# A change to a kernel

A Trainium2 kernel in raw Bass. Each change is traced through the code before it is run; then its result is given, and at the end why.

## The inputs

From the reference program:

~~~python
D_MODEL = 1024
BATCH = 1
SEQ = 512
DEPTH = 2
DEC_BATCH = 8
DEC_SEQ = 8
PAST_LEN = 2048
PAGE_SIZE = 128
N_MIXERS = 2
N_MLSTM = (DEPTH + 1) // 2
N_SWA = DEPTH // 2
MLSTM_HEADS = 4
MLSTM_DV = D_MODEL // MLSTM_HEADS
MLSTM_DK = MLSTM_DV // 2
MLSTM_CHUNK = 64
SWA_HEAD_DIM = 64
SWA_HEADS = D_MODEL // SWA_HEAD_DIM
SWA_KV_HEADS = 4
SWA_GROUP = SWA_HEADS // SWA_KV_HEADS
WINDOW = 128
ROT_DIM = SWA_HEAD_DIM // 4
ROPE_THETA = 500000.0
D_FF = 2816
CONV_W = 3
EPS = 1e-6
kernel_name = 'hybrid_mlstm_swa_convglu_step'
_drawn_inputs = setup_inputs
def setup_inputs(seed: int = 0) -> dict:
    key = jax.random.key(seed)
    ks = jax.random.split(key, 24)
    f32 = jnp.float32
    nrm = lambda k, shape, s: jax.random.normal(k, shape, f32) * s
    w_buf = min(WINDOW, PAST_LEN)
    mlstm_in_width = 2 * MLSTM_HEADS * MLSTM_DK + 2 * MLSTM_HEADS * MLSTM_DV + 2 * MLSTM_HEADS
    swa_in_width = (SWA_HEADS + 2 * SWA_KV_HEADS) * SWA_HEAD_DIM
    b_gates = jnp.concatenate([
        nrm(ks[0], (N_MLSTM, MLSTM_HEADS), 0.1),
        3.0 + nrm(ks[1], (N_MLSTM, MLSTM_HEADS), 0.1)], axis=-1)
    return {
        'x_prompt': nrm(ks[2], (BATCH, SEQ, D_MODEL), 1.0),
        'x_sample': nrm(ks[3], (DEC_BATCH, DEC_SEQ, D_MODEL), 1.0),
        'state_mlstm_C': nrm(ks[4], (N_MLSTM, DEC_BATCH, MLSTM_HEADS, MLSTM_DK, MLSTM_DV), 0.1),
        'state_mlstm_n': nrm(ks[5], (N_MLSTM, DEC_BATCH, MLSTM_HEADS, MLSTM_DK), 0.5),
        'state_mlstm_m': nrm(ks[6], (N_MLSTM, DEC_BATCH, MLSTM_HEADS), 1.0),
        'cache_swa_k': nrm(ks[7], (N_SWA, DEC_BATCH, w_buf, SWA_KV_HEADS, SWA_HEAD_DIM), 1.0),
        'cache_swa_v': nrm(ks[8], (N_SWA, DEC_BATCH, w_buf, SWA_KV_HEADS, SWA_HEAD_DIM), 1.0),
        'state_ffn_conv': nrm(ks[9], (DEPTH, DEC_BATCH, CONV_W - 1, D_FF), 1.0),
        'norm_mix': 1.0 + nrm(ks[10], (DEPTH, D_MODEL), 0.02),
        'norm_ffn': 1.0 + nrm(ks[11], (DEPTH, D_MODEL), 0.02),
        'w_mlstm_in': nrm(ks[12], (N_MLSTM, D_MODEL, mlstm_in_width), D_MODEL ** -0.5),
        'b_mlstm_gates': b_gates,
        'mlstm_head_norm': 1.0 + nrm(ks[13], (N_MLSTM, MLSTM_HEADS * MLSTM_DV), 0.02),
        'w_mlstm_out': nrm(ks[14], (N_MLSTM, MLSTM_HEADS * MLSTM_DV, D_MODEL), (MLSTM_HEADS * MLSTM_DV) ** -0.5),
        'w_swa_qkv': nrm(ks[15], (N_SWA, D_MODEL, swa_in_width), D_MODEL ** -0.5),
        'swa_q_norm': 1.0 + nrm(ks[16], (N_SWA, SWA_HEAD_DIM), 0.02),
        'swa_k_norm': 1.0 + nrm(ks[17], (N_SWA, SWA_HEAD_DIM), 0.02),
        'swa_sinks': nrm(ks[18], (N_SWA, SWA_HEADS), 0.5),
        'w_swa_out': nrm(ks[19], (N_SWA, SWA_HEADS * SWA_HEAD_DIM, D_MODEL), (SWA_HEADS * SWA_HEAD_DIM) ** -0.5),
        'w_ffn_up': nrm(ks[20], (DEPTH, D_MODEL, 2 * D_FF), D_MODEL ** -0.5),
        'ffn_conv_w': nrm(ks[21], (DEPTH, CONV_W, D_FF), CONV_W ** -0.5),
        'ffn_conv_b': nrm(ks[22], (DEPTH, D_FF), 0.02),
        'w_ffn_down': nrm(ks[23], (DEPTH, D_FF, D_MODEL), D_FF ** -0.5),
    }
def setup_inputs(seed=0):
    import zlib
    import numpy as np
    out = dict(_drawn_inputs(seed))
    spreads = {}
    factors = {'mlstm_head_norm': 4.544,
     'swa_q_norm': 8.0,
     'swa_k_norm': 2.834,
     'swa_sinks': 64.0,
     'ffn_conv_b': 4.068}
    for name, (base, spread) in spreads.items():
        noise = np.random.default_rng([zlib.crc32(name.encode()), seed]).standard_normal(out[name].shape)
        drawn = base * np.exp(spread * noise) if base else spread * noise
        out[name] = __import__('jax').numpy.asarray(drawn.astype(out[name].dtype))
    for name, factor in factors.items():
        out[name] = (out[name] * factor).astype(out[name].dtype)
    return out
~~~

## The kernel

This version passes the check below. Parts that the changes do not touch are left out, as marked.

~~~python
import concourse.bass as bass
from concourse import mybir
from contextlib import ExitStack
D = 1024
SEQ = 512
NB, TB = 8, 8
NS = NB * TB
T = SEQ + NS
HALF = T // 2
KD = D // 128
FF = 2816
KF = FF // 128
TT = 5
ROWS = [128, 128, 128, 128, NS]
MH, DK, DV = 4, 128, 256
AH, KVH, HD = 16, 4, 64
WIN = 128
PAST = 2048
EPS = 1e-6
WSCALE = 64.0
NEG = -1.0e30
KEYS = WIN + NS
RING = 4
GC = 2 + SEQ + NB * (2 + TB)
CC = GC - 2
NCO = 2 + NB * 2
SEGS = [("qk", 8), ("v", 8), ("o", 8), ("mout", 8), ("up0", 44), ("down0", 32),
        ("qkv", 12), ("sout", 8), ("up1", 44), ("down1", 32)]
SEG0 = {}
_n = 0
for _name, _count in SEGS:
    SEG0[_name] = _n
    _n += _count
UNITS = _n
DOWN_K = [6, 6, 5, 5]
CONST = [("ident", 128), ("ones", 128), ("eps", 1), ("sel", 4 * 128), ("cmask", 128), ("bmask", NS), ("blk", NB),
# ... lines 37 to 39 left out
COFF = {}
# ... lines 41 to 44 left out
NCONST = _n
NKEPT = COFF["pmask"][0]
NMASK = COFF["keep"][0] - NKEPT
NFIRST = COFF["sel"][0]
def build(nc, I, O):
    f32, f16, bf16 = mybir.dt.float32, mybir.dt.float16, mybir.dt.bfloat16
    ALU, ACT, AX = mybir.AluOpType, mybir.ActivationFunctionType, mybir.AxisListType
    ctx = ExitStack()
    with ctx:
        ctx.enter_context(nc.allow_non_contiguous_dma(reason="small state vectors"))
        def sb(name, shape, dt=f32, into=ctx):
            return into.enter_context(nc.sbuf_tensor(name, shape, dt))
        def sem(name):
            return ctx.enter_context(nc.semaphore(name))
        C = sb("C", [128, NKEPT])
        ident16 = sb("ident16", [128, 128], bf16)
        mask16 = sb("mask16", [128, 256 + NB * KEYS], bf16)
        xT = sb("xT", [128, KD, T])
# ... lines 63 to 74 left out
        def const(name, rows=128):
            a, b = COFF[name]
            return C[0:rows, a:b]
        ident, ones, eps = const("ident"), const("ones"), const("eps")
        ph = ExitStack()
# ... lines 80 to 84 left out
        ph = ExitStack()
# ... lines 86 to 95 left out
        R = sb("R", [4, 2 * SEQ + 3 * NS], into=ph)
# ... lines 97 to 103 left out
        FG = sb("FG", [4, T], into=early)
        GL = sb("GL", [4, T], into=early)
        GA2 = sb("GA2", [4, T], into=early)
        GM = sb("GM", [4, T], into=early)
        LI = sb("LI", [4, T], into=early)
        GB = sb("GB", [4, T], into=early)
        WS = sb("WS", [4, T], into=early)
# ... lines 111 to 126 left out
        ph = ExitStack()
# ... lines 128 to 140 left out
        P = sb("P", [128, 2, 1024], into=ph)
        masks = P[:, :, :].rearrange("p a b -> p (a b)")[:, 0:NMASK]
        PT = sb("PT", [128, 2, 2, 512], into=ph)
        st = sb("st", [128, 2, 6, 4], into=ph)
        ph.close()
        ph = ExitStack()
        hH = sb("hH", [128, KF, T], f16, into=ph)
        hL = sb("hL", [128, KF, T], f16, into=ph)
        G = sb("G", [128, 2, GC], into=ph)
        acc = sb("acc", [128, 2, GC], into=ph)
        h32 = sb("h32", [128, 2, T], into=ph)
        crow = sb("crow", [NCO, 2, FF], into=ph)
        ph.close()
        ph = ExitStack()
        ytok = sb("ytok", [128, TT, D], into=ph)
        ph.close()
        PS = ctx.enter_context(nc.psum_tensor("PS", [128, 8, 512], f32))
        def pair(p):
            return PS[:, 2 * p:2 * p + 2, 0:HALF]
        def halves(ap):
            return ap.rearrange("p (a b) -> p a b", a=2)
        dI, dC, dMask = sem("dI"), sem("dC"), sem("dMask")
        dX = [sem(f"dX{tt}") for tt in range(TT)]
        dRows, dGate, dMisc = sem("dRows"), sem("dGate"), sem("dMisc")
        staged = [sem(f"staged{i}") for i in range(RING)]
        hi_ready, lo_ready, unit_used = sem("hi_ready"), sem("lo_ready"), sem("unit_used")
        x_tr = sem("x_tr")
        par_tr, par_in = sem("par_tr"), sem("par_in")
        masks_in = sem("masks_in")
        out_done = sem("out_done")
        chA, chV, chP = sem("act_chain"), sem("dve_chain"), sem("pool_chain")
        chains = {"A": 0, "V": 0, "P": 0}
        def link(which, eng, ins):
            s = {"A": chA, "V": chV, "P": chP}[which]
            chains[which] += 1
            ins.then_inc(s, 1)
            eng.wait_ge(s, chains[which])
        nrm = [{s: sem(f"norm{i}_{s}") for s in ("ps", "rs", "tmp", "hi", "lo")} for i in range(4)]
        free = {s: sem(s + "_free") for s in ("qk", "v", "o", "mout", "qkv", "sout", "down0", "down1")}
        tile_done = {s: sem(s + "_tile_done") for s in ("v", "qkv")}
        gsem = {s: sem("gate_" + s) for s in ("w_hi", "w_lo", "ps", "in", "softplus", "scans", "rows", "tr", "cols", "m_out", "kt", "kw", "kts")}
        hsem = {s: sem("head_" + s) for s in ("s", "e1", "e1b", "dt", "e", "w", "kwm", "num", "cp", "cpi", "cs",
# ... lines 183 to 190 left out
        res = {s: (sem(s + "_res_x"), sem(s + "_res_sq")) for s in ("mout", "sout", "down0", "down1")}
        ctr, cin = sem("conv_out_tr"), sem("conv_out_in")
        ytr, yA, yV = sem("y_tr"), sem("y_in_act"), sem("y_in_dve")
# ... lines 194 to 197 left out
        def unit(name, i, u):
            n0 = SEG0[name]
            return n0 + 4 * i + u, u % RING, n0 // RING + i + u // RING
        def ahead(n):
            return n[0] + RING, n[1], n[2] + 1
        def split_act(act, n):
            num, slot, turn = n
            act.wait_ge(staged[slot], (turn + 1) * 16)
            if not (isinstance(num, int) and num < RING):
                act.wait_ge(unit_used, num - (RING - 1))
            nc.scalar.activation(wH[:, slot, :], stage[:, slot, :], ACT.Copy, scale=WSCALE).then_inc(hi_ready, 1)
        def split_dve(dve, n):
            num, slot, turn = n
            dve.wait_ge(hi_ready, num + 1)
            nc.vector.scalar_tensor_tensor(out=wL[:, slot, :], in0=stage[:, slot, :], scalar=WSCALE,
                                           in1=wH[:, slot, :], op0=ALU.mult,
                                           op1=ALU.subtract).then_inc(lo_ready, 1)
        THREE = [(0, 0), (0, 1), (1, 0)]
        def fm_unit(pe, n, ks, xs, out, first, last, k_wait=None):
            num, slot, _ = n
            pe.wait_ge(lo_ready, num + 1)
            w = (wH, wL)
            for j, k in enumerate(ks):
                if k_wait is not None:
                    k_wait(k)
                for a, b in THREE:
                    for hf in range(2):
                        m = nc.tensor.matmul(out[:, hf, :], w[a][:, slot, 128 * j:128 * (j + 1)],
                                             xs[b][:, k, HALF * hf:HALF * (hf + 1)],
                                             start=(first and j == 0 and (a, b) == THREE[0]),
                                             stop=(last and j == len(ks) - 1 and (a, b) == THREE[2]))
            m.then_inc(unit_used, 1)
        def pe_fm_seg(pe, name, ready, bank_wait=None):
            with pe.Fori(0, 2) as i:
                for u in range(4):
                    if bank_wait is not None:
                        bank_wait(u)
                    pe.wait_ge(free[name], 4 * i + u + 1)
                    fm_unit(pe, unit(name, i, u), range(KD), (hnH, hnL), pair(u), True, True,
                            k_wait=ready if u == 0 else None)
# ... lines 238 to 259 left out
        def tm_done(eng, name, c, tt):
            if tt < TT - 1:
                eng.wait_ge(tile_done[name], (TT - 1) * c + tt + 1)
            else:
                eng.wait_ge(unit_used, SEG0[name] + 4 * c + 4)
        def pe_norm(pe, i, summed, count):
            pe.wait_ge(summed, count)
            for hf in range(2):
                m = nc.tensor.matmul(PS[:, 6 + hf, 0:HALF], ones, sqsum[:, HALF * hf:HALF * (hf + 1)],
                                     start=True, stop=True)
            m.then_inc(nrm[i]["ps"], 1)
        def act_norm(act, i):
            act.preload_act_table_set("natural_log_exp_and_others")
            act.wait_ge(nrm[i]["ps"], 1)
            link("A", act, nc.scalar.activation(halves(rstd[:, :]), pair(3), ACT.Ln, bias=eps, scale=1.0 / D))
            nc.scalar.activation(rstd[:, :], rstd[:, :], ACT.Exp, scale=-0.5).then_inc(nrm[i]["rs"], 1)
            for k in range(KD):
                act.wait_ge(nrm[i]["tmp"], k + 1)
                nc.scalar.activation(hnH[:, k, :], ntmp[:, k % 2, :], ACT.Copy).then_inc(nrm[i]["hi"], 1)
        def dve_norm(dve, i, row):
            dve.wait_ge(nrm[i]["rs"], 1)
            def low(k):
                dve.wait_ge(nrm[i]["hi"], k + 1)
                nc.vector.tensor_tensor(hnL[:, k, :], ntmp[:, k % 2, :], hnH[:, k, :],
                                        ALU.subtract).then_inc(nrm[i]["lo"], 1)
            for k in range(KD):
                if k >= 2:
                    dve.wait_ge(nrm[i]["lo"], k - 1)
                nc.vector.scalar_tensor_tensor(out=ntmp[:, k % 2, :], in0=xT[:, k, :], scalar=pd[:, k, row:row + 1],
                                               in1=rstd[:, :], op0=ALU.mult,
                                               op1=ALU.mult).then_inc(nrm[i]["tmp"], 1)
                if k:
                    low(k - 1)
            low(KD - 1)
        def residual(dve, name, m, p):
            sx, ss = res[name]
            nc.vector.scalar_tensor_tensor(out=halves(xT[:, m, :]), in0=pair(p), scalar=1.0 / WSCALE,
                                           in1=halves(xT[:, m, :]), op0=ALU.mult, op1=ALU.add).then_inc(sx, 1)
            dve.wait_ge(sx, m + 1)
            nc.vector.tensor_tensor(sq[:, :], xT[:, m, :], xT[:, m, :], ALU.mult).then_inc(free[name], 1)
            dve.wait_ge(free[name], m + 1 + (4 if name in ("mout", "sout") else 2))
            nc.vector.tensor_tensor(sqsum[:, :], sqsum[:, :], sq[:, :], ALU.add).then_inc(ss, 1)
            dve.wait_ge(ss, m + 1)
        def dve_fm_res(dve, name):
            link("V", dve, nc.vector.memset(sqsum[:, :], 0.0))
            with dve.Fori(0, 2) as it:
                for u in range(4):
                    n = unit(name, it, u)
                    dve.wait_ge(unit_used, n[0] + 1)
                    residual(dve, name, 4 * it + u, u)
                    split_dve(dve, ahead(n))
        def act_splits(act, name, iters):
            with act.Fori(0, iters) as it:
                for u in range(4):
                    split_act(act, ahead(unit(name, it, u)))
        def pe_ffn(pe, L):
            up, down, f = f"up{L}", f"down{L}", ff[L]
            with pe.Fori(0, KF // 2) as i:
                for s in range(2):
                    pe.wait_ge(f["gate"], 2 * i + s + 1)
                    fm_unit(pe, unit(up, i, 2 * s), range(KD), (hnH, hnL), pair(2 * s), True, True,
                            k_wait=(lambda k: pe.wait_ge(nrm[2 * L + 1]["lo"], k + 1)) if s == 0 else None)
                    pe.wait_ge(f["h32"], 2 * i + s + 1)
                    fm_unit(pe, unit(up, i, 2 * s + 1), range(KD), (hnH, hnL), pair(2 * s + 1), True, True)
            pe.wait_ge(f["h32"], 2 + KF - 1)
            def two(i, name=down):
                for s in range(2):
                    pe.wait_ge(free[name], 2 * i + s + 1)
                    k0 = 0
                    for u in range(4):
                        n = SEG0[name] + 8 * i + 4 * s + u, u, None
                        fm_unit(pe, n, range(k0, k0 + DOWN_K[u]), (hH, hL), pair(s), u == 0, u == 3,
                                k_wait=(lambda k: pe.wait_ge(f["hL"], k + 3)) if s == 0 else None)
                        k0 += DOWN_K[u]
            with pe.Fori(0, 3) as i:
                two(i)
            if L == 1:
                for g in range(2 * KF // 4):
                    if g >= 4:
                        pe.wait_ge(cin, g - 3)
                    pe.wait_ge(f["tail"], KF)
                    for q in range(4):
                        lay, t = divmod(4 * g + q, KF)
                        m = nc.tensor.transpose(PS[0:NCO, 4 + g % 4, 128 * q:128 * (q + 1)],
                                                convO[:, lay, t, :], ident)
                    m.then_inc(ctr, 1)
            two(3)
        def act_ffn(act, L):
            up, down, f = f"up{L}", f"down{L}", ff[L]
            act.preload_act_table(ACT.Gelu)
            with act.Fori(0, KF // 2) as i:
                for s in range(2):
                    t = 2 * i + s
                    ng, nu = unit(up, i, 2 * s), unit(up, i, 2 * s + 1)
                    act.wait_ge(f["hist"], t + 1)
                    act.wait_ge(unit_used, ng[0] + 1)
                    ps = pair(2 * s)
                    nc.scalar.activation(G[:, s, 2:2 + HALF], ps[:, 0, :], ACT.Copy, scale=1.0 / WSCALE)
                    nc.scalar.activation(G[:, s, 2 + HALF:2 + SEQ], ps[:, 1, 0:SEQ - HALF], ACT.Copy,
                                         scale=1.0 / WSCALE)
                    nc.scalar.activation(
                        G[:, s, 2 + SEQ:GC].rearrange("p (b c) -> p b c", c=2 + TB)[:, :, 2:2 + TB],
                        ps[:, 1, SEQ - HALF:HALF].rearrange("p (b c) -> p b c", c=TB), ACT.Copy,
                        scale=1.0 / WSCALE).then_inc(f["gate"], 1)
                    act.wait_ge(f["gate"], t + 3)
                    nc.scalar.activation(acc[:, s, 0:CC], G[:, s, 2:GC], ACT.Identity, bias=pff[:, t, 38 + L:39 + L],
                                         scale=pff[:, t, 32 + 3 * L + 2:33 + 3 * L + 2]).then_inc(f["acc"], 1)
                    split_act(act, ahead(ng))
                    act.wait_ge(f["conv"], t + 3)
                    nc.scalar.activation(acc[:, s, 0:CC], acc[:, s, 0:CC], ACT.Gelu).then_inc(f["gelu"], 1)
                    split_act(act, ahead(nu))
                    act.wait_ge(f["h32"], t + 3)
                    nc.scalar.activation(hH[:, t, :], h32[:, s, :], ACT.Copy).then_inc(f["hH"], 1)
            with act.Fori(0, 3) as i:
                for u in range(8):
                    split_act(act, (SEG0[down] + 8 * i + u + RING, u % 4, (SEG0[down] + u) // 4 + 2 * i + 1))
            if L == 1:
                for g in range(2 * KF // 4):
                    act.wait_ge(ctr, g + 1)
                    nc.scalar.activation(crow[:, :, :].rearrange("p a b -> p (a b)")[:, 512 * g:512 * (g + 1)],
                                         PS[0:NCO, 4 + g % 4, :], ACT.Copy).then_inc(cin, 1)
                for u in range(4):
                    split_act(act, (SEG0[down] + 24 + u + RING, u, (SEG0[down] + 24) // 4 + 1))
            else:
                for u in range(8):
                    split_act(act, (SEG0[down] + 24 + u + RING, u % 4, (SEG0[down] + 24 + u) // 4 + 1))
        def dve_ffn(dve, L):
            up, down, f = f"up{L}", f"down{L}", ff[L]
            with dve.Fori(0, KF // 2) as i:
                for s in range(2):
                    t = 2 * i + s
                    ng, nu = unit(up, i, 2 * s), unit(up, i, 2 * s + 1)
                    dve.wait_ge(f["acc"], t + 1)
                    nc.vector.scalar_tensor_tensor(
                        out=acc[:, s, 0:CC], in0=G[:, s, 0:CC], scalar=pff[:, t, 32 + 3 * L:33 + 3 * L],
                        in1=acc[:, s, 0:CC], op0=ALU.mult, op1=ALU.add).then_inc(f["half"], 1)
                    dve.wait_ge(f["half"], t + 1)
                    nc.vector.scalar_tensor_tensor(
                        out=acc[:, s, 0:CC], in0=G[:, s, 1:1 + CC], scalar=pff[:, t, 33 + 3 * L:34 + 3 * L],
                        in1=acc[:, s, 0:CC], op0=ALU.mult, op1=ALU.add).then_inc(f["conv"], 1)
                    split_dve(dve, ahead(ng))
                    dve.wait_ge(unit_used, nu[0] + 1)
                    dve.wait_ge(f["gelu"], t + 1)
                    dve.wait_ge(f["hL"], t + 1)
                    ps = pair(2 * s + 1)
                    for out, a, b in (
                            (h32[:, s, 0:HALF], ps[:, 0, :], acc[:, s, 0:HALF]),
                            (h32[:, s, HALF:SEQ], ps[:, 1, 0:SEQ - HALF], acc[:, s, HALF:SEQ]),
                            (h32[:, s, SEQ:T].rearrange("p (b c) -> p b c", c=TB),
                             ps[:, 1, SEQ - HALF:HALF].rearrange("p (b c) -> p b c", c=TB),
                             acc[:, s, 2 + SEQ:GC].rearrange("p (b c) -> p b c", c=2 + TB)[:, :, 0:TB])):
                        last = nc.vector.scalar_tensor_tensor(out=out, in0=a, scalar=1.0 / WSCALE, in1=b,
                                                              op0=ALU.mult, op1=ALU.mult)
                    last.then_inc(f["h32"], 1)
                    split_dve(dve, ahead(nu))
                    dve.wait_ge(f["hH"], t + 1)
                    nc.vector.tensor_tensor(hL[:, t, :], h32[:, s, :], hH[:, t, :],
                                            ALU.subtract).then_inc(f["hL"], 1)
            link("V", dve, nc.vector.memset(sqsum[:, :], 0.0))
            def two(i, last):
                for s in range(2):
                    for u in range(4):
                        if last and s == 1:
                            break
                        v = 4 * s + u
                        split_dve(dve, (SEG0[down] + 8 * i + v + RING, u, None))
                    dve.wait_ge(unit_used, SEG0[down] + 8 * i + 4 * s + 4)
                    residual(dve, down, 2 * i + s, s)
            with dve.Fori(0, 3) as i:
                two(i, False)
            two(3, L == 1)
        def pool_ffn(pool, L):
            f = ff[L]
            nc.gpsimd.memset(G[:, :, 0:2], 0.0).then_inc(pads, 1)
            pool.wait_ge(pads, L + 1)
            with pool.Fori(0, KF // 2) as i:
                for s in range(2):
                    t = 2 * i + s
                    pool.wait_ge(f["conv"], t + 1)
                    nc.gpsimd.tensor_copy(
                        G[:, s, 2 + SEQ:GC].rearrange("p (b c) -> p b c", c=2 + TB)[:, :, 0:2],
                        pff[:, t, 16 * L:16 * L + 16].rearrange("p (b c) -> p b c", c=2)).then_inc(f["hist"], 1)
                    pool.wait_ge(f["gate"], t + 3)
                    nc.gpsimd.tensor_copy(convO[:, L, t, 0:2], G[:, s, SEQ:SEQ + 2])
                    nc.gpsimd.tensor_copy(
                        convO[:, L, t, 2:NCO].rearrange("p (b c) -> p b c", c=2),
                        G[:, s, 2 + SEQ:GC].rearrange("p (b c) -> p b c", c=2 + TB)[:, :, TB:TB + 2]) \
                        .then_inc(f["tail"], 1)
                    pool.wait_ge(f["tail"], t + 1)
        wcol = [0, 512, 896, 1152]
        MEMORY_BANKS = ((0, 2), (3, 7))
        TRANSPOSES = [("cache", i) for i in range(4)] + [("q", (c, tt)) for c in range(2) for tt in range(TT)] \
            + [("k", tt) for tt in range(TT)]
        NTR = len(TRANSPOSES)
        TR_ACT = [g for g in range(NTR) if g < NTR - TT or (NTR - g) % 2]
        TR_DVE = [g for g in range(NTR) if g not in TR_ACT]
        ITEMS = [(n, j) for n in range(4) for j in range(KVH)] + [(-1, b) for b in range(NB)]
        NI = len(ITEMS)
        ACT_PT = [sum(n != 0 for n, _ in ITEMS[:x + 1]) for x in range(NI)]
        DVE_PT = [sum(n >= 0 for n, _ in ITEMS[:x + 1]) for x in range(NI)]
# ... lines 460 to 476 left out
        def out_of(x):
            n, j = ITEMS[x]
            if n >= 0:
                return (PS[:, 6 + x % 2, 0:256].rearrange("p (a q) -> p a q", a=2),
                        slice(128 * n, 128 * (n + 1)), slice(2 * j, 2 * j + 2))
            return (PS[:, 6 + x % 2, 0:64].rearrange("p (a q) -> p a q", a=KD),
                    slice(SEQ + TB * j, SEQ + TB * (j + 1)), slice(0, KD))
        @block.tensor
        def _(pe):
# ... lines 486 to 552 left out
            def o_banks(u):
                if u == 2:
                    pe.wait_ge(free["v"], TT + 10)
                    pe.wait_ge(gsem["cols"], 1)
                if u == 3:
                    pe.wait_ge(gsem["kts"], 1)
# ... lines 559 to 586 left out
                def prompt_sums(bank):
                    for j in range(4):
                        lhs = ones if bank == 6 else vM[:, j, 256 * h + 128 * (bank - 4):][:, 0:128]
                        nc.tensor.matmul(PS[:, bank, 128 * j:SEQ], lhs, w[:, wcol[j]:wcol[j] + SEQ - 128 * j],
                                         start=(j == 0), stop=(j == 3), skip_group_check=True)
                def sample_sums(e):
                    nc.tensor.matmul(PS[:, 1, NS * e:NS * (e + 1)], vM[0:NS, 4, 256 * h + 128 * e:][:, 0:128],
                                     w[0:NS, 1280:1280 + NS], start=True, stop=False, skip_group_check=True)
                    for b in range(NB):
                        nc.tensor.matmul(PS[:, 1, NS * e + TB * b:NS * e + TB * (b + 1)],
                                         C0[:, h % 2, b, 128 * e:128 * (e + 1)], qs[:, h % 2, TB * b:TB * (b + 1)],
                                         start=False, stop=(b == NB - 1), skip_group_check=True)
# ... lines 599 to 609 left out
            def head_norm(h):
                pe.wait_ge(hsem["sq"], 2 * h + 2)
                for hf in range(2):
                    for e in range(2):
                        m = nc.tensor.matmul(PS[:, 4 + hf, 0:HALF], ones, ntmp[:, e, HALF * hf:HALF * (hf + 1)],
                                             start=(e == 0), stop=(e == 1))
                m.then_inc(hsem["ss"], 1)
# ... lines 617 to 760 left out
                            def mov(a):
                                return a.rearrange("p (a r t) -> p r a t", r=2, t=TB)[:, r]
# ... lines 763 to 770 left out
            for x in range(NI):
                if x + 2 < NI:
                    scores(x + 2)
                turn(x)
                if x:
                    values(x - 1)
            values(NI - 1)
            pe.wait_ge(asem["ol"], NI)
            pe_fm_seg(pe, "sout", None)
            pe_norm(pe, 3, res["sout"][1], KD)
            pe.wait_ge(nrm[3]["rs"], 1)
            pe_ffn(pe, 1)
            pe.wait_ge(res["down1"][0], KD)
            pe.wait_ge(cin, 2 * KF // 4)
            for tt in range(TT):
                if tt == 4:
                    pe.wait_ge(yA, 1)
                r = ROWS[tt]
                for k in range(KD):
                    m = nc.tensor.transpose(PS[0:r, 2 * (tt % 4) + k // 4, 128 * (k % 4):128 * (k % 4 + 1)],
                                            xT[:, k, 128 * tt:128 * tt + r], ident)
                m.then_inc(ytr, 1)
        @block.scalar
        def _(act):
            for s in ("qk", "o"):
                act.sem_inc(free[s], 4)
            act.sem_inc(free["qkv"], TT)
            for L in range(2):
                act.sem_inc(ff[L]["gate"], 2)
            act.wait_ge(dI, 16)
            for tt in (0, 2, 4):
                act.wait_ge(x_tr, tt + 1)
                r = ROWS[tt]
                src = PS[:, 2 * (tt % 3):2 * (tt % 3) + 2, :].rearrange("p a (k t) -> p (a k) t", t=128)[:, :, 0:r]
# ... lines 805 to 809 left out
            act.wait_ge(gsem["w_hi"], 1)
            nc.scalar.activation(gwH[:, :, :], gwS[:, :, :], ACT.Copy, scale=WSCALE).then_inc(gsem["w_hi"], 1)
            act_norm(act, 0)
            split_act(act, (2, 2, 0))
# ... lines 814 to 816 left out
            nc.scalar.activation(halves(LI[:, :]), PS[0:4, 6:8, 0:HALF], ACT.Identity, bias=gb[:, 0:1],
                                 scale=1.0 / WSCALE).then_inc(gsem["in"], 1)
            nc.scalar.activation(halves(FG[:, :]), PS[32:36, 6:8, 0:HALF], ACT.Identity, bias=gb[:, 1:2],
                                 scale=1.0 / WSCALE).then_inc(gsem["in"], 1)
            act.wait_ge(gsem["in"], 2)
            link("A", act, nc.scalar.activation(GL[:, :], FG[:, :], ACT.Abs))
            link("A", act, nc.scalar.activation(GL[:, :], GL[:, :], ACT.Exp, scale=-1.0))
            nc.scalar.activation(GL[:, :], GL[:, :], ACT.Ln, bias=ones[0:4, 0:1]).then_inc(gsem["softplus"], 1)
            for i, scale in enumerate((1.0 / WSCALE, DK ** -0.5 / WSCALE)):
                for u in range(4):
                    n = unit("qk", i, u)
                    act.wait_ge(unit_used, n[0] + 1)
                    nc.scalar.activation(halves((qT, kT)[i][:, u, :]), pair(u), ACT.Copy, scale=scale) \
                        .then_inc(free["qk"], 1)
# ... lines 831 to 839 left out
            act.wait_ge(gsem["cols"], 1)
# ... lines 841 to 893 left out
            def rms(c):
                act.wait_ge(asem["rss"], c + 1)
                link("A", act, nc.scalar.activation(rss[:, :, :], rss[:, :, :], ACT.Ln, bias=eps, scale=1.0 / HD))
                nc.scalar.activation(rss[:, :, :], rss[:, :, :], ACT.Exp, scale=-0.5).then_inc(asem["rs"], 1)
# ... lines 898 to 932 left out
            def out_high(x):
                act.wait_ge(asem["o"], x + 1)
                src, cols, tiles = out_of(x)
                nc.scalar.activation(hnH[:, tiles, cols], src, ACT.Copy).then_inc(asem["oh"], 1)
            exps(0)
            exps(1)
            for x in range(NI):
                n, j = ITEMS[x]
                act.wait_ge(asem["t"], x + 1)
                if n != 0:
                    if x >= 2:
                        act.wait_ge(asem["o"], x - 1)
                    if n > 0:
                        nc.scalar.activation(PT[:, x % 2, 0, :], PS[:, 4, :], ACT.Copy).then_inc(asem["ptA"], 1)
                    else:
                        nc.scalar.activation(PT[:, x % 2, 0, 0:128], PS[:, 4, 0:128], ACT.Copy)
                        nc.scalar.activation(PT[0:NS, x % 2, 0, 128:256], PS[0:NS, 4, 128:256], ACT.Copy) \
                            .then_inc(asem["ptA"], 1)
                if x + 2 < NI:
                    exps(x + 2)
                if x:
                    out_high(x - 1)
            out_high(NI - 1)
            act_splits(act, "sout", 2)
            act_norm(act, 3)
            act_ffn(act, 1)
            for tt in (0, 2, 4):
                act.wait_ge(ytr, tt + 1)
                r = ROWS[tt]
                nc.scalar.activation(ytok[0:r, tt, :].rearrange("p (a b) -> p a b", a=2),
                                     PS[0:r, 2 * (tt % 4):2 * (tt % 4) + 2, :], ACT.Copy).then_inc(yA, 1)
        @block.vector
        def _(dve):
            dve.sem_inc(free["v"], TT)
            dve.sem_inc(free["mout"], 4)
            dve.sem_inc(free["sout"], 4)
            for L in range(2):
                dve.sem_inc(free[f"down{L}"], 2)
                dve.sem_inc(ff[L]["conv"], 2)
                dve.sem_inc(ff[L]["h32"], 2)
                dve.sem_inc(ff[L]["hL"], 2)
            dve.wait_ge(dI, 16)
            nc.vector.tensor_copy(ident16[:, :], ident)
            for tt in (1, 3):
# ... lines 977 to 980 left out
                dve.wait_ge(xV, tt // 2 + 1)
                nc.vector.tensor_tensor(sq8[:, :, cols], xT[:, :, cols], xT[:, :, cols], ALU.mult).then_inc(xqV, 1)
            split_dve(dve, (0, 0, 0))
            split_dve(dve, (1, 1, 0))
# ... lines 985 to 989 left out
            nc.vector.tensor_copy(pff[:, 0:12, :].rearrange("p k r -> p (k r)"), PS[:, 2, 0:480])
            nc.vector.tensor_copy(pff[:, 12:KF, :].rearrange("p k r -> p (k r)"), PS[:, 3, 0:400]).then_inc(par_in, 1)
            dve.wait_ge(par_in, 1)
            dve_norm(dve, 0, 0)
# ... lines 994 to 1003 left out
            def samples(a):
                return a.rearrange("p (b t) -> p b t", t=TB)
# ... lines 1006 to 1034 left out
            nc.vector.tensor_copy(n0T[:, :], PS[:, 5, 64:96]).then_inc(gsem["cols"], 1)
            dve.wait_ge(gsem["cols"], 1)
# ... lines 1037 to 1061 left out
            def head_keys(h):
                if h:
                    dve.wait_ge(hsem["csi"], 2 * h)
                link("V", dve, nc.vector.tensor_copy(dec[:, :].unsqueeze(2),
                                                     samples(wis[:, h % 2, NS:2 * NS])[:, :, TB - 1:TB]))
                link("V", dve, nc.vector.tensor_scalar(wsm[:, :], const("blk", NS), gcol[0:NS, 4, 4 + h:5 + h], None,
                                                       ALU.mult))
                nc.vector.tensor_tensor(kwm[:, :, :], kts[:, 128 * h:128 * (h + 1)].unsqueeze(1).to_broadcast([NS, NB, DK]),
                                        wsm[:, :].unsqueeze(2).to_broadcast([NS, NB, DK]), ALU.mult) \
                    .then_inc(hsem["kwm"], 1)
            def head_outputs(h):
                dve.wait_ge(hsem["abs"], h + 1)
                dve.wait_ge(hsem["e1b"], h + 1)
                nc.vector.tensor_tensor(sq[:, 0:SEQ], sq[:, 0:SEQ], e1b[:, h % 2, :], ALU.max)
                link("V", dve, nc.vector.tensor_tensor(sq[:, SEQ:T], sq[:, SEQ:T], wis[:, h % 2, 0:NS], ALU.max))
                link("V", dve, nc.vector.reciprocal(rstd[:, :], sq[:, :]))
                for e, hs in enumerate((hsA, hsB)):
                    nc.vector.tensor_tensor(hs[:, 0:SEQ], rstd[:, 0:SEQ], PS[:, 4 + e, :], ALU.mult)
                    m = nc.vector.tensor_tensor(hs[:, SEQ:T], rstd[:, SEQ:T], PS[:, 1, NS * e:NS * (e + 1)], ALU.mult)
                m.then_inc(hsem["hs"], 1)
            def head_new_memory(h):
                dve.wait_ge(hsem["cp"], h + 1)
                if h >= 2:
                    dve.wait_ge(c_out[h % 2], 32 * (h // 2))
                n0h = n0T[:, :].rearrange("p (b h) -> p b h", h=MH)[:, :, h]
                nc.vector.tensor_copy(Cp[:, h % 2, :], PS[:, 7, 0:DV])
                nc.vector.tensor_copy(nnew[:, h:h + 1], PS[:, 7, 256:257])
                link("V", dve, nc.vector.tensor_tensor(nmul[:, :], n0h, dec[:, :], ALU.mult))
                nc.vector.tensor_tensor(nnew[:, 4:36].rearrange("p (b h) -> p b h", h=MH)[:, :, h], nmul[:, :],
                                        PS[:, 7, 257:257 + NB], ALU.add).then_inc(hsem["cpi"], 1)
            def head_new_memories(h, rnd):
                dve.wait_ge(hsem["cs"], 2 * h + rnd + 1)
                for i in range(2):
                    for g in range(2):
                        b = 4 * g + 2 * rnd + i
                        m = nc.vector.scalar_tensor_tensor(
                            out=C0[:, h % 2, b, :], in0=C0[:, h % 2, b, :], scalar=dec[:, b:b + 1],
                            in1=PS[:, MEMORY_BANKS[rnd][g], 256 * i:256 * (i + 1)], op0=ALU.mult, op1=ALU.add)
                m.then_inc(hsem["csi"], 1)
            def head_gate(h):
                dve.wait_ge(hsem["rs"], h + 1)
                for e, hs in enumerate((hsA, hsB)):
                    link("V", dve, nc.vector.scalar_tensor_tensor(out=hs[:, :], in0=hs[:, :],
                                                                  scalar=pd[:, 2 * h + e, 4:5], in1=rstd[:, :],
                                                                  op0=ALU.mult, op1=ALU.mult))
                    nc.vector.tensor_tensor(hs[:, :], hs[:, :], so[:, 2 * h + e, :], ALU.mult).then_inc(hsem["f"], 1)
                for e, hs in enumerate((hsA, hsB)):
                    dve.wait_ge(hsem["hi"], 2 * h + e + 1)
                    nc.vector.tensor_tensor(hnL[:, 2 * h + e, :], hs[:, :], hnH[:, 2 * h + e, :],
                                            ALU.subtract).then_inc(hsem["lo"], 1)
# ... lines 1112 to 1208 left out
            def out_low(x):
                dve.wait_ge(asem["oh"], x + 1)
                src, cols, tiles = out_of(x)
                nc.vector.tensor_tensor(hnL[:, tiles, cols], src, hnH[:, tiles, cols],
                                        ALU.subtract).then_inc(asem["ol"], 1)
# ... lines 1214 to 1221 left out
                    dve.wait_ge(asem["t"], x + 1)
                    if x >= 2:
                        dve.wait_ge(asem["o"], x - 1)
                    nc.vector.tensor_copy(PT[:, x % 2, 1, :], PS[:, 5, :]).then_inc(asem["ptV"], 1)
                if x + 1 < NI:
                    normalise(x + 1)
                if x:
                    out_low(x - 1)
            out_low(NI - 1)
            dve_fm_res(dve, "sout")
            dve_norm(dve, 3, 3)
            dve_ffn(dve, 1)
            for tt in (1, 3):
                dve.wait_ge(ytr, tt + 1)
                nc.vector.tensor_copy(ytok[:, tt, :].rearrange("p (a b) -> p a b", a=2),
                                      PS[:, 2 * tt:2 * tt + 2, :]).then_inc(yV, 1)
        @block.sync
        def _(sp):
            def load(n, src, cols=1024):
                num, slot, _turn = n
                if not (isinstance(num, int) and num < RING):
                    sp.wait_ge(lo_ready, num - (RING - 1))
                sp.dma_start(stage[:, slot, 0:cols].rearrange("p (k c) -> p k c", k=src.shape[1]), src) \
                    .then_inc(staged[slot], 16)
            def k_major(w):
                return w.rearrange("(k p) c -> p k c", p=128)
            win, wqkv = k_major(I["w_mlstm_in"][0]), k_major(I["w_swa_qkv"][0])
            def fm(name, w, c0, first=0):
                for i in range(first):
                    for u in range(4):
                        load(unit(name, i, u), w[:, :, c0 + 512 * i + 128 * u:][:, :, 0:128])
                if first < 2:
                    with sp.Fori(first, 2) as i:
                        for u in range(4):
                            load(unit(name, i, u), w[:, :, bass.ds(i * 512 + (c0 + 128 * u), 128)])
            def tm(name, w, c0, chunks):
                with sp.Fori(0, chunks) as c:
                    for u in range(4):
                        load(unit(name, c, u), w[:, 2 * u:2 * u + 2, bass.ds(c * 512 + c0, 512)])
            def ffn(L):
                up, down = k_major(I["w_ffn_up"][L]), k_major(I["w_ffn_down"][L])
                with sp.Fori(0, KF // 2) as i:
                    for u in range(4):
                        load(unit(f"up{L}", i, u), up[:, :, bass.ds(i * 256 + (FF * (u % 2) + 128 * (u // 2)), 128)])
                with sp.Fori(0, KD) as m:
                    k0 = 0
                    for u in range(4):
                        load(unit(f"down{L}", m, u), down[:, k0:k0 + DOWN_K[u], bass.ds(m * 128, 128)],
                             128 * DOWN_K[u])
                        k0 += DOWN_K[u]
            sp.dma_start(C[:, 0:NFIRST], I["const"][:, 0:NFIRST]).then_inc(dI, 16)
            for tt in range(4):
                sp.dma_start(xtok[:, tt, :], I["x_prompt"][0, 128 * tt:128 * (tt + 1), :]).then_inc(dX[tt], 16)
            sp.dma_start(xtok[0:NS, 4, :], I["x_sample"].rearrange("b t d -> (b t) d")).then_inc(dX[4], 16)
            for rows, src in ((rowsD[0:2, :], I["norm_mix"]), (rowsD[2:4, :], I["norm_ffn"]),
                              (rowsD[4:5, :], I["mlstm_head_norm"]),
                              (rowsF[0:32, :], I["state_ffn_conv"].rearrange("l b r c -> (l b r) c")),
                              (rowsF[32:38, :], I["ffn_conv_w"].rearrange("l j c -> (l j) c")),
                              (rowsF[38:40, :], I["ffn_conv_b"])):
                sp.dma_start(rows, src).then_inc(dRows, 16)
            fm("qk", win, 0, first=1)
            tm("v", win, 2 * MH * DK, 2)
            fm("o", win, 2 * MH * DK + MH * DV)
            fm("mout", k_major(I["w_mlstm_out"][0]), 0)
            ffn(0)
            tm("qkv", wqkv, 0, 3)
            fm("sout", k_major(I["w_swa_out"][0]), 0)
            ffn(1)
        @block.gpsimd
        def _(pool):
            def load(dst, src, s):
                pool.dma_start(dst, src).then_inc(s, 16)
            outs = [0]
            def store(dst, src, s=None):
                if s is None:
                    s = out_done
                    outs[0] += 1
                pool.dma_start(dst, src).then_inc(s, 16)
            nc.gpsimd.memset(gwS[:, :, :], 0.0).then_inc(gsem["w_hi"], 1)
            pool.wait_ge(gsem["w_hi"], 1)
            win = I["w_mlstm_in"][0].rearrange("(k p) c -> p k c", p=128)
            g0 = 2 * MH * DK + 2 * MH * DV
# ... lines 1304 to 1310 left out
            def load_c(h):
                load(C0[:, h % 2, :, :], I["state_mlstm_C"][0, :, h].rearrange("b d e -> d b e"), dC0[h % 2])
            pool.wait_ge(lo_ready, 2)
            load_c(0)
            load_c(1)
            for name in ("k", "v"):
                store(O["sample_" + name][0, :, 0:WIN - TB], I["cache_swa_" + name][0, :, TB:WIN])
            pool.wait_ge(gsem["rows"], 1)
            store(O["prompt_m"].rearrange("a b h -> h (a b)"), GB[:, SEQ - 1:SEQ], gsem["m_out"])
            store(O["sample_m"][0].rearrange("b h -> h b"),
                  GB[:, SEQ:T].rearrange("p (b t) -> p b t", t=TB)[:, :, TB - 1], gsem["m_out"])
            for h in range(MH):
                pool.wait_ge(hsem["csi"], 2 * h + 2)
                store(O["sample_C"][0, :, h].rearrange("b d e -> d b e"), C0[:, h % 2, :, :], c_out[h % 2])
                store(O["prompt_C"][0, 0, h], Cp[:, h % 2, :], c_out[h % 2])
                if h + 2 < MH:
                    pool.wait_ge(c_out[h % 2], 32 * (h // 2 + 1))
                    load_c(h + 2)
            pool.wait_ge(hsem["nin"], 1)
            store(O["prompt_n"][0, 0], nrow[0:4, :])
            store(O["sample_n"][0].rearrange("b h d -> (b h) d"), nrow[4:36, :])
            pool.wait_ge(gsem["m_out"], 32)
            pool.wait_ge(c_out[0], 64)
            pool.wait_ge(c_out[1], 64)
            pool.wait_ge(out_done, 16 * outs[0])
            pool.wait_ge(nrm[1]["lo"], 1)
            pool_ffn(pool, 0)
            pool.wait_ge(unit_used, SEG0["qkv"])
            load(masks, I["const"][:, NKEPT:NKEPT + NMASK], dMask)
            for dst, name in ((Kc, "k"), (Vc, "v")):
# ... lines 1341 to 1345 left out
            for t in range(TB):
                load(sinkr[t:128:TB, :], I["swa_sinks"].rearrange("a h -> h a"), asem["kz"])
            pool.wait_ge(asem["rope"], 3)
            pool.wait_ge(free["qkv"], TT * 4)
            for name, c in (("k", 1024), ("v", 1280)):
                store(O["prompt_" + name][0, 0].rearrange("t h d -> t (h d)"), qtok[:, 3, c:c + 256])
                for b in range(NB):
                    store(O["sample_" + name][0, b, WIN - TB:WIN].rearrange("t h d -> t (h d)"),
                          qtok[TB * b:TB * (b + 1), 4, c:c + 256])
            pool.wait_ge(out_done, 16 * outs[0])
            pool.wait_ge(nrm[3]["lo"], 1)
            pool_ffn(pool, 1)
            pool.wait_ge(cin, 2 * KF // 4)
            for L in range(2):
                store(O["prompt_conv"][L, 0], crow[0:2, L, :])
                store(O["sample_conv"][L].rearrange("b r c -> (b r) c"), crow[2:NCO, L, :])
            for tt in range(TT):
                pool.wait_ge((yA, yV)[tt % 2], tt // 2 + 1)
                if tt < 4:
                    store(O["y_prompt"][0, 128 * tt:128 * (tt + 1), :], ytok[:, tt, :])
                else:
                    store(O["y_sample"].rearrange("b t d -> (b t) d"), ytok[0:NS, 4, :])
            pool.wait_ge(out_done, 16 * outs[0])
def constants():
    import numpy as np
    c = np.zeros((128, NCONST), np.float32)
    def put(name, a, rows=128):
        lo, hi = COFF[name]
        c[0:rows, lo:hi] = a
    put("ident", np.eye(128))
    put("ones", 1.0)
    put("eps", EPS)
    put("sel", np.kron(np.eye(4), np.ones((1, 128))), 4)
    s, t = np.arange(128)[:, None], np.arange(128)[None, :]
    put("cmask", np.where(t >= s, 0.0, NEG))
    s, t = np.arange(NS)[:, None], np.arange(NS)[None, :]
    put("bmask", np.where((s // TB == t // TB) & (t >= s), 0.0, NEG), NS)
    put("blk", s // TB == np.arange(NB)[None, :], NS)
    pos = np.zeros((128, TT), np.float32)
    for tt in range(4):
        pos[:, tt] = 128 * tt + np.arange(128)
    pos[0:NS, 4] = PAST + np.arange(NS) % TB
    half = 8
    inv = np.float32(500000.0) ** (-np.arange(half, dtype=np.float32) * np.float32(2.0) / np.float32(16))
    ang = pos[:, :, None] * inv.astype(np.float32)[None, None, :]
    put("cos", np.cos(ang).reshape(128, -1))
    put("sin", np.sin(ang).reshape(128, -1))
    i, j = np.arange(128)[:, None], np.arange(256)[None, :]
    put("pmask", np.where((j >= i) & (j <= i + 128), 0.0, NEG))
    m = np.full((128, NB, KEYS), NEG, np.float32)
    t = np.arange(128) % TB
    for b in range(NB):
        m[:, b, 0:WIN] = np.where(np.arange(WIN)[None, :] >= t[:, None], 0.0, NEG)
        m[:, b, WIN + TB * b:WIN + TB * (b + 1)] = np.where(np.arange(TB)[None, :] <= t[:, None], 0.0, NEG)
    put("smask", m.reshape(128, -1))
    first = np.zeros(T, bool)
    first[0] = True
    first[SEQ::TB] = True
    put("keep", np.where(first, 0.0, 1.0), 4)
    put("drop", np.where(first, NEG, 0.0), 4)
    return c
_INS = ["x_prompt", "x_sample", "state_mlstm_C", "state_mlstm_n", "state_mlstm_m", "cache_swa_k", "cache_swa_v",
# ... lines 1408 to 1410 left out
_OUTS = [("y_prompt", (1, SEQ, D)), ("y_sample", (NB, TB, D)),
# ... lines 1412 to 1415 left out
def kernel(**inputs):
# ... lines 1417 to 1423 left out
    I = {n: nc.dram_tensor("in_" + n, a.shape, f32, kind="ExternalInput").ap() for n, a in arrays.items()}
    O = {n: nc.dram_tensor("out_" + n, shape, f32, kind="ExternalOutput").ap() for n, shape in _OUTS}
# ... lines 1426 to 1429 left out
~~~

## The check

Each version is built for the chip and then run in the instruction-level simulator with its race detector on. The run must end, and the outputs must be finite and agree with the reference within bounds. A version can fail by a data race, a semaphore race, a deadlock, NaN or inf, wrong values, a read of memory that it has not written, or a refusal by the build. The simulator fills memory that was never written with NaN and refuses most reads of bytes that still belong to an earlier tile.

## Change 1, to the kernel above

~~~diff
--- before.py
+++ after.py
@@ -150,8 +150,6 @@
         acc = sb("acc", [128, 2, GC], into=ph)
         h32 = sb("h32", [128, 2, T], into=ph)
         crow = sb("crow", [NCO, 2, FF], into=ph)
-        ph.close()
-        ph = ExitStack()
         ytok = sb("ytok", [128, TT, D], into=ph)
         ph.close()
         PS = ctx.enter_context(nc.psum_tensor("PS", [128, 8, 512], f32))
@@ -167,7 +165,7 @@
         x_tr = sem("x_tr")
         par_tr, par_in = sem("par_tr"), sem("par_in")
         masks_in = sem("masks_in")
-        out_done = sem("out_done")
+        out_done, y_out = sem("out_done"), sem("y_out")
         chA, chV, chP = sem("act_chain"), sem("dve_chain"), sem("pool_chain")
         chains = {"A": 0, "V": 0, "P": 0}
         def link(which, eng, ins):
@@ -343,7 +341,39 @@
                         m = nc.tensor.transpose(PS[0:NCO, 4 + g % 4, 128 * q:128 * (q + 1)],
                                                 convO[:, lay, t, :], ident)
                     m.then_inc(ctr, 1)
-            two(3)
+            if L == 0:
+                two(3)
+                return
+            pe.wait_ge(cin, 2 * KF // 4)
+            for m in range(6):
+                stripe(pe, m)
+            for s in range(2):
+                pe.wait_ge(free[down], 6 + s + 1)
+                k0 = 0
+                for u in range(4):
+                    fm_unit(pe, (SEG0[down] + 24 + 4 * s + u, u, None), range(k0, k0 + DOWN_K[u]), (hH, hL), pair(s),
+                            u == 0, u == 3)
+                    k0 += DOWN_K[u]
+                if s == 1:
+                    stripe(pe, 6)
+            stripe(pe, 7)
+        def stripe(pe, m):
+            pe.wait_ge(res["down1"][0], m + 1)
+            if m >= 2:
+                pe.wait_ge(yA, m - 1)
+                pe.wait_ge(yV, m - 1)
+            b = 4 + 2 * (m % 2)
+            for tt in range(4):
+                t = nc.tensor.transpose(PS[:, b, 128 * tt:128 * (tt + 1)], xT[:, m, 128 * tt:128 * (tt + 1)], ident)
+            t = nc.tensor.transpose(PS[0:NS, b + 1, 0:128], xT[:, m, SEQ:T], ident)
+            t.then_inc(ytr, 1)
+        def act_stripe(act, m):
+            act.wait_ge(ytr, m + 1)
+            nc.scalar.activation(ytok[:, 0:4, 128 * m:128 * (m + 1)],
+                                 PS[:, 4 + 2 * (m % 2), :].rearrange("p (a t) -> p a t", a=4), ACT.Copy).then_inc(yA, 1)
+        def dve_stripe(dve, m):
+            dve.wait_ge(ytr, m + 1)
+            nc.vector.tensor_copy(ytok[0:NS, 4, 128 * m:128 * (m + 1)], PS[0:NS, 5 + 2 * (m % 2), 0:128]).then_inc(yV, 1)
         def act_ffn(act, L):
             up, down, f = f"up{L}", f"down{L}", ff[L]
             act.preload_act_table(ACT.Gelu)
@@ -378,8 +408,12 @@
                     act.wait_ge(ctr, g + 1)
                     nc.scalar.activation(crow[:, :, :].rearrange("p a b -> p (a b)")[:, 512 * g:512 * (g + 1)],
                                          PS[0:NCO, 4 + g % 4, :], ACT.Copy).then_inc(cin, 1)
+                for m in range(6):
+                    act_stripe(act, m)
                 for u in range(4):
                     split_act(act, (SEG0[down] + 24 + u + RING, u, (SEG0[down] + 24) // 4 + 1))
+                for m in (6, 7):
+                    act_stripe(act, m)
             else:
                 for u in range(8):
                     split_act(act, (SEG0[down] + 24 + u + RING, u % 4, (SEG0[down] + 24 + u) // 4 + 1))
@@ -427,7 +461,19 @@
                     residual(dve, down, 2 * i + s, s)
             with dve.Fori(0, 3) as i:
                 two(i, False)
-            two(3, L == 1)
+            if L == 0:
+                two(3, False)
+                return
+            for m in range(6):
+                dve_stripe(dve, m)
+            for u in range(4):
+                split_dve(dve, (SEG0[down] + 24 + u + RING, u, None))
+            for s in range(2):
+                dve.wait_ge(unit_used, SEG0[down] + 24 + 4 * s + 4)
+                nc.vector.scalar_tensor_tensor(out=halves(xT[:, 6 + s, :]), in0=pair(s), scalar=1.0 / WSCALE,
+                                               in1=halves(xT[:, 6 + s, :]), op0=ALU.mult,
+                                               op1=ALU.add).then_inc(res[down][0], 1)
+                dve_stripe(dve, 6 + s)
         def pool_ffn(pool, L):
             f = ff[L]
             nc.gpsimd.memset(G[:, :, 0:2], 0.0).then_inc(pads, 1)
@@ -780,16 +826,6 @@
             pe_norm(pe, 3, res["sout"][1], KD)
             pe.wait_ge(nrm[3]["rs"], 1)
             pe_ffn(pe, 1)
-            pe.wait_ge(res["down1"][0], KD)
-            pe.wait_ge(cin, 2 * KF // 4)
-            for tt in range(TT):
-                if tt == 4:
-                    pe.wait_ge(yA, 1)
-                r = ROWS[tt]
-                for k in range(KD):
-                    m = nc.tensor.transpose(PS[0:r, 2 * (tt % 4) + k // 4, 128 * (k % 4):128 * (k % 4 + 1)],
-                                            xT[:, k, 128 * tt:128 * tt + r], ident)
-                m.then_inc(ytr, 1)
         @block.scalar
         def _(act):
             for s in ("qk", "o"):
@@ -956,11 +992,6 @@
             act_splits(act, "sout", 2)
             act_norm(act, 3)
             act_ffn(act, 1)
-            for tt in (0, 2, 4):
-                act.wait_ge(ytr, tt + 1)
-                r = ROWS[tt]
-                nc.scalar.activation(ytok[0:r, tt, :].rearrange("p (a b) -> p a b", a=2),
-                                     PS[0:r, 2 * (tt % 4):2 * (tt % 4) + 2, :], ACT.Copy).then_inc(yA, 1)
         @block.vector
         def _(dve):
             dve.sem_inc(free["v"], TT)
@@ -1231,10 +1262,6 @@
             dve_fm_res(dve, "sout")
             dve_norm(dve, 3, 3)
             dve_ffn(dve, 1)
-            for tt in (1, 3):
-                dve.wait_ge(ytr, tt + 1)
-                nc.vector.tensor_copy(ytok[:, tt, :].rearrange("p (a b) -> p a b", a=2),
-                                      PS[:, 2 * tt:2 * tt + 2, :]).then_inc(yV, 1)
         @block.sync
         def _(sp):
             def load(n, src, cols=1024):
@@ -1287,6 +1314,15 @@
             tm("qkv", wqkv, 0, 3)
             fm("sout", k_major(I["w_swa_out"][0]), 0)
             ffn(1)
+            for m in range(8):
+                sp.wait_ge(yA, m + 1)
+                cols = slice(128 * m, 128 * (m + 1))
+                sp.dma_start(O["y_prompt"][0].rearrange("(a p) d -> p a d", p=128)[:, :, cols],
+                             ytok[:, 0:4, cols]).then_inc(y_out, 16)
+                sp.wait_ge(yV, m + 1)
+                sp.dma_start(O["y_sample"].rearrange("b t d -> (b t) d")[:, cols],
+                             ytok[0:NS, 4, cols]).then_inc(y_out, 16)
+            sp.wait_ge(y_out, 16 * 16)
         @block.gpsimd
         def _(pool):
             def load(dst, src, s):
@@ -1359,12 +1395,6 @@
             for L in range(2):
                 store(O["prompt_conv"][L, 0], crow[0:2, L, :])
                 store(O["sample_conv"][L].rearrange("b r c -> (b r) c"), crow[2:NCO, L, :])
-            for tt in range(TT):
-                pool.wait_ge((yA, yV)[tt % 2], tt // 2 + 1)
-                if tt < 4:
-                    store(O["y_prompt"][0, 128 * tt:128 * (tt + 1), :], ytok[:, tt, :])
-                else:
-                    store(O["y_sample"].rearrange("b t d -> (b t) d"), ytok[0:NS, 4, :])
             pool.wait_ge(out_done, 16 * outs[0])
 def constants():
     import numpy as np
~~~

### Trace

1. The hunks, in order.
   - `ytok` joins the phase of `hH, hL, G, acc, h32, crow` instead of overlaying it.
   - Semaphore `y_out` is new.
   - `pe_ffn`: for L=1, a wait on `cin`, six stripes, the last two down products, and stripes 6 and 7. The helpers `stripe`, `act_stripe` and `dve_stripe` use banks 4-7, `ytr`, `yA` and `yV`.
   - `act_ffn`: stripes 0-5, four splits, stripes 6 and 7.
   - `dve_ffn`: stripes 0-5, four splits, then two bare residual adds, each with its stripe.
   - The old output transposes and copies are removed from PE, ACT and DVE.
   - SP gets 16 stores on `y_out`; the Pool stores of y go.

2. Space. The phase in bytes per partition: `hH` and `hL` 2·25344 = 50688, `G` and `acc` 2·4752 = 9504, `h32` 4608, `crow` 22528, `ytok` 20480, total 107808. Lines 63 to 74 are left out, so the persistent part can only be estimated. `xT` is 18432, `stage` about 16384, `wH`+`wL` about 16384, `hnH`+`hnL` about 18432, and `ntmp`, `sq`, `sqsum`, `rstd` about 11520. `pff`, `convO`, `mask16` and `C` add about 14500. That gives roughly 95.9 KB, and 203.7 KB in all. The Trainium skill's SBUF page puts usable space near 208 KiB, 212992 bytes. The margin is about 9 KB, though not provable from print.

3. Does `ytok` now lie over bytes still in use? Within its phase it is stacked after `crow`, overlapping none of its mates. Older phases' tiles at those addresses belong to work before `ffn(1)`. Pool waits `out_done` for its `qtok` stores, then runs `pool_ffn`, whose history copies feed the gate path. `act_stripe(0)` follows `cin`, whose transposes wait `f["tail"]` at `KF`, and those Pool copies follow that `out_done` wait. The attention readers finish before `sout`. Nothing live remains there.

4. PE before stripe 0. Banks 4-7 last held the `convO` transposes, g = 0..10. `pe.wait_ge(cin, 2 * KF // 4)` is 11, so all ACT copies are complete. Stripe 0 waits `res["down1"][0] >= 1`, reached by the add that wrote `xT[:, 0, :]`. Stripe 5 waits 6, and the DVE loop of three trips gives exactly 6.

5. Are the stripe banks reused too soon? m=0 uses banks 4,5; m=1 uses 6,7; m=2 uses 4,5 and waits `yA >= 1`, `yV >= 1`, meaning stripe 0 is read. m=5 waits 4 on each, so stripe 3 is out of 6,7. m=7 waits 6, stripe 5. ACT reads bank b, DVE reads bank b+1, so those two never share a bank. Both wait `ytr >= m+1`, raised on the fifth transpose. The Trainium skill's tensor engine page says matmuls complete in program order, so the four before it have landed.

6. Operand shapes. `xT[:, m, 128*tt:...]` is [128,128] to a [128,128] fp32 slot; `xT[:, m, SEQ:T]` is [128,64] to `PS[0:NS, b+1, 0:128]`, [64,128]. ACT's source is one 2 KiB bank viewed [128,4,128], matching `ytok[:, 0:4, 128m:128m+128]`. DVE's copy is [64,128] both sides. All legal, with PSUM only read by ACT and DVE.

7. Is there a cycle among the last units? With D = `SEG0["down1"]`, DVE's third trip splits up to D+27, as 8·2+7+4 = 27. PE can therefore run stripes 0-5 and then D+24..D+27 without a new split. `free[down]` starts at 2 and gains 6, giving 8; the waits are 7 and 8, both met. ACT's split of D+28+u needs `unit_used >= D+25+u`; for u=3 that is D+28, which PE's s=0 group supplies. ACT reaches it after stripe 5, which PE has already issued.

8. DVE then splits D+28..D+31 from `hi_ready`, and waits `unit_used >= D+28`. It adds m=6 and raises `res` to 7. PE's s=1 group needs only those splits, then stripe 6 needs `res >= 7` and `yA, yV >= 5`. DVE's stripe 6 needs `ytr >= 7`, then `unit_used >= D+32`, already passed by PE. The add for m=7 raises `res` to 8 and PE issues stripe 7. ACT takes stripes 6 and 7. The chain ends.

9. SP cannot hold this up: its load of D+31 waits `lo_ready >= D+28`, satisfied by the split of D+27, before any stripe. Its `yA` waits follow all loads.

10. Accumulator banks. The m=6 product overwrites pair(0), banks 0,1, after `free >= 7`, raised after residual 4 read it. m=7 overwrites pair(1) after 8, residual 5. DVE's read of pair(0) for m=6 overlaps only PE writes to banks 2,3 and 6,7. Dropping `k_wait` in the last group is covered: PE's earlier trips waited `f["hL"]` up to 21+3 = 24, the final count.

11. What went with the removed blocks? The wait `res["down1"][0] >= KD` is replaced per stripe. The final `sq` and `sqsum` updates for m=6,7 have no later reader. `xT[:, 6]` and `xT[:, 7]` are written by the add before stripes 6 and 7 read them, and other stripes read other rows of `xT`.

12. Stores. The prompt destination is [128,4,128], row 128a+p, equal to `ytok`'s layout. The sample destination is [64,128]. Each follows its own `yA` or `yV` wait. Could interleaved column stores count as overlapping? They name disjoint elements; `sample_C[0, :, h]` for h=0 and h=1 already interleaves on separate semaphores. Sixteen DMAs add 256 to `y_out`, and the sole wait is 256, so no partial total is tested. Pool's `outs[0]` falls along with its removed stores.

13. Every output column is covered: m=0..7 by 128 gives 1024, over prompt tiles 0-3 and the sample rows. Each value is the same transpose of the same final `xT`.

14. Forecast: a pass. The riskiest new access is stripe m overwriting the bank pair of stripe m-2, closed by the waits `yA, yV >= m-1`. The residual doubt is the SBUF total, which rests partly on unseen lines.

Verdict before the run: it passes the check (chance of passing: 88 in 100).

### Result

The version passed the check. It also gave the right result on a Trainium2 chip.

## Why change 1 passed

A near version deadlocked:

~~~text
DeadlockException: Deadlock detected!
simulate(): machine quiescent with 18 timeline(s) still parked — deadlock:
  core 0 I-4036: parked on SemWait { wait: SyncWait { sync_type: semaphore, id: 246, ant_name: Some("y_in_act"), wait_mode: sem_ge_imm, wait_value: Some(1), wait_reg: None }, receive_overhead_ns: 12 }
  core 0 I-5553: parked on SemWait { wait: SyncWait { sync_type: semaphore, id: 117, ant_name: Some("unit_used"), wait_mode: sem_ge_imm, wait_value: Some(197), wait_reg: None }, receive_overhead_ns: 8 }
[cut]
~~~

From that version to this one:

~~~diff
--- before.py
+++ after.py
@@ -409,7 +409,9 @@
                     nc.scalar.activation(crow[:, :, :].rearrange("p a b -> p (a b)")[:, 512 * g:512 * (g + 1)],
                                          PS[0:NCO, 4 + g % 4, :], ACT.Copy).then_inc(cin, 1)
+                for m in range(6):
+                    act_stripe(act, m)
                 for u in range(4):
                     split_act(act, (SEG0[down] + 24 + u + RING, u, (SEG0[down] + 24) // 4 + 1))
-                for m in range(8):
+                for m in (6, 7):
                     act_stripe(act, m)
             else:
@@ -463,8 +465,8 @@
                 two(3, False)
                 return
+            for m in range(6):
+                dve_stripe(dve, m)
             for u in range(4):
                 split_dve(dve, (SEG0[down] + 24 + u + RING, u, None))
-            for m in range(6):
-                dve_stripe(dve, m)
             for s in range(2):
                 dve.wait_ge(unit_used, SEG0[down] + 24 + 4 * s + 4)
~~~

The easiest break is a cycle between PE's stripes and the last weight splits. PE issues stripes 0 to 5 before unit `SEG0[down] + 24`. From m=2 on, each stripe waits `pe.wait_ge(yA, m - 1)` and the same on `yV`. ACT's split of `SEG0[down] + 28` waits `unit_used` at `SEG0[down] + 25`. `SEG0["down1"]` is 172, so that value is 197, reached only when PE has consumed unit 196, after all six stripes. The lines that keep it right are the `for m in range(6):` loops of `act_stripe` and `dve_stripe` placed before the splits.

The near version put the splits first on both engines. Its message matches. I-5553, likely ACT's first late split, is parked on `unit_used` at 197. I-4036, likely PE's stripe 2, is parked on `y_in_act` at 1. By the code DVE would sit in `split_dve`, waiting `hi_ready` for a split that ACT has not made; the printed part of the message does not show this. Moving only ACT's loop would leave PE waiting for `yV` at 1 (not run). The rule comes from the code: an engine runs its waits in program order, so a count due behind a parked wait never arrives.

The trace in hindsight. The forecast was right. Steps 7 and 8 decided it: their counts recompute, and they place ACT's late splits after stripe 5.

Step 10 is false in "overlaps only PE writes to banks 2,3 and 6,7". Stripe 6 has b = 4, so it uses banks 4,5, and it waits for that very add. Stripe 5, on 6,7, was read out earlier. Only banks 2,3 remain.

Step 2 is false in "roughly 95.9 KB": its parts add to 95652 bytes, so its total is 203460, not "203.7 KB". That step rested on left-out lines and estimates. The pass settles its space doubt.

Step 7 did not say that DVE's stripes must also precede its splits, although the order it traced has them so.

To carry over. When output work is interleaved with a ring of staged weights, compare on each engine the order of the copies that free PSUM banks with the splits that wait on PE's unit count. Every copy that PE needs before it consumes the next unit must stand ahead of the split waiting for that unit.
